# A change to a kernel

A Trainium2 kernel in raw Bass. Each change is traced through the code before it is run; then its result is given, and at the end why.

## The inputs

From the reference program:

~~~python
D_MODEL = 1024
BATCH = 1
SEQ = 256
DEPTH = 2
GRID_W = 64
CTX_LEN = 256
NA_HEAD_DIM = 64
NA_HEADS = (D_MODEL // 2) // NA_HEAD_DIM
NA_WIDTH = NA_HEADS * NA_HEAD_DIM
NA_KH = 8
NA_KW = 16
ML_HEAD_DIM = 128
ML_HEADS = (D_MODEL // 2) // ML_HEAD_DIM
ML_WIDTH = ML_HEADS * ML_HEAD_DIM
ML_CHUNK = 128
ML_GATE_CAP = 15.0
AB_IN_WIDTH = 3 * NA_WIDTH + 4 * ML_WIDTH + 4 * ML_HEADS
RW_HEAD_DIM = 64
RW_HEADS = D_MODEL // RW_HEAD_DIM
RW_DECAY_LORA = 64
RW_AAA_LORA = 64
RW_GATE_LORA = 160
RW_GN_EPS = 64e-5
D_FF = 4 * D_MODEL
ROPE_BASE = 10000.0
NORM_EPS = 1e-6
N_EVEN = (DEPTH + 1) // 2
N_ODD = DEPTH // 2
BLOCK = 128
D_FF_2 = 2816
EPS = 1e-6
SB_HEADS = 8
SB_HEAD_DIM = 64
SB_WIDTH = SB_HEADS * SB_HEAD_DIM
SG_GROUPS = 8
SG_GROUP_DIM = 64
SG_WIDTH = SG_GROUPS * SG_GROUP_DIM
SG_CHUNK = 128
EVEN_IN = 3 * SB_WIDTH + 2 * SG_WIDTH
EVEN_MIX = SB_WIDTH + SG_WIDTH
MLA_HEADS = 16
MLA_NOPE = 64
MLA_ROPE = 32
MLA_QK = MLA_NOPE + MLA_ROPE
MLA_V = 64
MLA_Q_LORA = 512
def setup_inputs(seed=0):
    out = dict(first_inputs(seed))
    for name, value in second_inputs(seed + 1).items():
        if name != "x":
            out[name + "_2"] = value
    return out
def setup_inputs(seed=0):
    import zlib
    import numpy as np
    out = dict(_drawn_inputs(seed))
    spreads = {}
    factors = {'na_q_norm': 8.0,
     'na_k_norm': 8.0,
     'na_rpb': 8.0,
     'ml_head_norm': 8.0,
     'rw_w1': 8.0,
     'rw_w2': 8.0,
     'rw_a0': 7.715,
     'rw_lnx_w': 6.427,
     'rw_lnx_b': 8.0,
     'ffn_pre_norm_2': 5.851,
     'mix_norm_2': 4.069,
     'sgu_ln_gain_2': 8.0,
     'sgu_ln_bias_2': 8.0,
     'mla_q_lora_gain_2': 8.0,
     'mla_kv_lora_gain_2': 8.0,
     'mla_q_gain_2': 8.0,
     'mla_k_gain_2': 8.0,
     'xmem_norm_2': 8.0,
     'xmem_mem_norm_2': 8.0,
     'xmem_q_gain_2': 8.0,
     'xmem_k_gain_2': 8.0,
     'ffn_post_norm_2': 7.003}
    for name, (base, spread) in spreads.items():
        noise = np.random.default_rng([zlib.crc32(name.encode()), seed]).standard_normal(out[name].shape)
        drawn = base * np.exp(spread * noise) if base else spread * noise
        out[name] = jnp.asarray(drawn.astype(out[name].dtype))
    for name, factor in factors.items():
        out[name] = (out[name] * factor).astype(out[name].dtype)
    return out
~~~

## The kernel

This version passes the check below. Parts that the changes do not touch are left out, as marked.

~~~python
from contextlib import ExitStack
import numpy as np
import concourse.bass as bass
from concourse import mybir
ALU = mybir.AluOpType
ACT = mybir.ActivationFunctionType
F32 = mybir.dt.float32
F32R = mybir.dt.float32r
I32 = mybir.dt.int32
AX = mybir.AxisListType
P = 128
T = 256
# ... lines 13 to 27 left out
    col, key = np.arange(P)[:, None] % GRID_W, np.arange(GRID_W)[None, :]
# ... lines 29 to 46 left out
        before = s64 > t64 if z == 0 else s64 < t64
# ... lines 48 to 81 left out
    def wait_ge(self, sem, value):
        if self.passed.get(sem.name, 0) < value:
            self.eng.wait_ge(sem, value)
            self.passed[sem.name] = value
def bidir_dual_stack(nc, a, out, scratch_mod, scratch_rpb, noted):
    const_at, n_const = constant_columns()
    with ExitStack() as ctx:
        def sb(name, shape, dt=F32):
            return ctx.enter_context(nc.sbuf_tensor(name, shape, dt))
# ... lines 91 to 95 left out
        def stage(side, name):
            stages[side.name] = name
# ... lines 98 to 102 left out
        def up(side, event=None):
            name = f"{stages[side.name]}_by_{side.name}"
            own[side.name] = (add(name, 1, event), count[name])
            return own[side.name][0], 1
        def landing(event):
            return add("landed_" + str(event).replace(" ", "_"), 16, ("dma", event))
        def latest(side):
            return own[side.name]
        def when(event):
            if noted is None:
                return sem("uncounted"), 1
            name, value = noted[event]
            return sem(name), value
        def also(event, same):
            now[event] = now[same]
        def bank(b, tile):
            last, tiles[b] = tiles.get(b), tile
            return (sem("setup_by_pe"), 0) if last is None else when(("read", last))
# ... lines 121 to 133 left out
        with ExitStack() as same_place:
            hT = same_place.enter_context(nc.sbuf_tensor("hT", [P, KT, 2 * T], F32))
            ring = same_place.enter_context(nc.sbuf_tensor("ring", [P, RING, SLAB], F32))
            arena = same_place.enter_context(nc.sbuf_tensor("arena", [P, ARENA], F32))
            sc = same_place.enter_context(nc.sbuf_tensor("sc", [P, 6, 512], F32))
# ... lines 139 to 240 left out
        AHEAD = {}
        for key, names, n in (("mlp0", mlp_slabs("mlp0"), 1), ("mlp0c", mlp_slabs("mlp0c"), 1),
                              ("mlp1", mlp_slabs("mlp1"), 1), ("pre0", ffn_slabs("pre0"), 1), ("sbg", sbg_slabs, 1),
                              ("mem0", mem_slabs(0), 1), ("post0", ffn_slabs("post0"), 1),
                              ("pre1", ffn_slabs("pre1"), 1), ("mem1", mem_slabs(1), 1),
                              ("post1", ffn_slabs("post1"), 1)):
# ... lines 247 to 264 left out
        def low_dve(dve, name, h):
            stage(dve, "split")
            k = slice(4 * h, min(4 * h + 4, slab_rows(name)))
            dve.wait_ge(*when(("high", name, h)))
            nc.vector.tensor_tensor(low_view(name)[:, k, :], raw_view(name)[:, k, :],
                                    high_view(name).bitcast(F32)[:, k, :], ALU.subtract)\
                .then_inc(*up(dve, ("low", name, h)))
# ... lines 272 to 316 left out
        def norm_act(act, key, src, needs=()):
# ... lines 318 to 397 left out
        def norm_tile_dve(dve, key, t):
            stage(dve, "norm")
            s = norm_stat(None, key)
            if key in PLUS and t == 0:
                layer, v, i = PLUS[key]
                nc.vector.tensor_scalar(plus_column(key), mcol(layer, v, i + 1), 1.0, None, ALU.add)\
                    .then_inc(*up(dve, (key, "scale")))
            dve.wait_ge(*when((key, "rstd", t)))
            for n in range(2):
                c = slice(512 * n, 512 * n + 512)
                nc.vector.tensor_scalar(norm_rows(key, t)[:, c], norm_tile(key, t)[:, c], s[:, 6 + t:7 + t], None,
                                        ALU.mult).then_inc(*up(dve, (key, "normed", t) if n else (key, "half normed", t)))
        def norm_turn_pe(pe, key):
            stage(pe, "norm")
# ... lines 412 to 423 left out
        def norm_out_act(act, key):
            stage(act, "norm")
# ... lines 426 to 429 left out
            for k in range(KT):
                b = k // 2
                if dest is None and b % 2 == 0:
# ... lines 433 to 435 left out
                to = hT[:, k, off:off + 256] if dest is None else dest[0][:, k, :]
                if shift is None:
# ... lines 438 to 440 left out
                if dest is not None:
                    ins.then_inc(*up(act, (key, "high", k)))
                else:
# ... lines 444 to 450 stand in the diff
            for k in range(KT):
# ... lines 452 to 457 stand in the diff
                    to = hT[:, k, off:off + 256]
                    if shift is None:
                        ins = nc.vector.tensor_scalar(to, src_, scale[:, k:k + 1], None, ALU.mult)
                    else:
                        ins = nc.vector.tensor_scalar(to, src_, scale[:, k:k + 1], shift[:, k:k + 1], ALU.mult, ALU.add)
                elif shift is None:
                    dve.wait_ge(*when((key, "high", 2 * b + 1)))
                    ins = nc.vector.scalar_tensor_tensor(dest[1][:, k, :], src_, scale[:, k:k + 1],
                                                         dest[0].bitcast(F32)[:, k, :], ALU.mult, ALU.subtract)
                else:
                    dve.wait_ge(*when((key, "high", 2 * b + 1)))
                    full = sc2[:, k % 2, 0:256]
                    nc.vector.tensor_scalar(full, src_, scale[:, k:k + 1], shift[:, k:k + 1], ALU.mult, ALU.add)\
                        .then_inc(*up(dve))
                    dve.wait_ge(*latest(dve))
                    ins = nc.vector.tensor_tensor(dest[1][:, k, :], full, dest[0].bitcast(F32)[:, k, :], ALU.subtract)
                ins.then_inc(*up(dve, ((key, "part"), k)))
                if k % 2:
                    also(("read", (key, b)), ((key, "part"), k))
            dve.wait_ge(*when((key, "turned", 3)))
        first_rows = {"L0a": sc[:, 0:4, :].rearrange("p (t a) b -> p t (a b)", t=2), "C0a": area(0, 2, 1024)}
        FIRST_BANKS = {"L0a": (4, 5, 6, 7), "C0a": (0, 1, 3, 4)}
        def first_rows_dve(dve):
            stage(dve, "norm")
# ... lines 482 to 487 left out
        def first_turn_pe(pe, key):
            stage(pe, "norm")
# ... lines 490 to 542 left out
        def rows_pe(pe, name, lhs, tiles, kt, n_total, banks, needs=(), only=None, each=None):
# ... lines 544 to 547 left out
            for n in range(0, n_total, 512):
# ... lines 549 to 553 left out
                for k0 in range(0, kt, 8):
                    s = slab(pe, (name, n // 512, k0 // 8))
                    nk = min(8, kt - k0)
                    for t, tile in enumerate(tiles):
                        if k0 == 0:
                            pe.wait_ge(*bank(where[t], (name, n // 512, tile)))
                        for k in range(nk):
                            if each is not None:
                                pe.wait_ge(*when((each, k0 + k)))
# ... lines 563 to 618 left out
        def bias_pool(pool):
            stage(pool, "bias")
            pool.wait_ge(*when(("dma", "rpb")))
# ... lines 622 to 624 left out
            pool.wait_ge(*when(("dma", "rpb rows")))
# ... lines 626 to 630 left out
            pool.wait_ge(*when(("dma", "bias")))
            pool.wait_ge(*when(("dma", "const rest")))
            nc.gpsimd.tensor_tensor(
                nab.rearrange("p a b c d -> p (a b c) d"),
                nab.rearrange("p a b c d -> p (a b c) d"),
                cst("window_add").unsqueeze(1).to_broadcast([P, 64, 64]), ALU.add).then_inc(*up(pool, "bias ready"))
            pool.wait_ge(*latest(pool))
        def setup_pe(pe):
            pe.wait_ge(*when(("dma", "const")))
            for i, (rows, ev) in enumerate(((ROWS_A, "vec_a"), (ROWS_B, "vec_b"))):
                pe.wait_ge(*when(("dma", ev)))
                pe.wait_ge(*bank(i, ("vec", i)))
                n = rows["rows"]
                nc.tensor.transpose(psum[:, i, 0:n], sc[0:n, i, 0:P], ident[0:n, 0:n]).then_inc(*up(pe, ("vec", "turned", i)))
# ... lines 645 to 658 left out
        def ada_matmuls(pe, part):
# ... lines 660 to 664 left out
            pe.wait_ge(*when(("dma", f"ada_b {part}")))
            pe.wait_ge(*when(("dma", "const")))
# ... lines 667 to 682 left out
        def fill(pe, queue, n):
            held = stages[pe.name]
            for _ in range(n):
                next(queue, None)
            stage(pe, held)
# ... lines 688 to 914 left out
        def att_pe(pe, key, units, needs=()):
# ... lines 916 to 923 left out
                    ins = nc.tensor.matmul(psum[:, i % 2, 0:u["keys"]], l, r, start=(j == 0), stop=(j == n - 1))
# ... lines 925 to 946 left out
        def pair_pe(pe, key, units, needs=(), queue=None, each=0):
            stage(pe, "att")
            for event in needs:
                pe.wait_ge(*when(event))
            def scores(n):
                for i in (2 * n, 2 * n + 1):
                    u = units[i]
                    pe.wait_ge(*bank(i % 2, (key, "s", i)))
                    (l, r), = u["qk"]
                    nc.tensor.matmul(psum[:, i % 2, 0:u["keys"]], l, r, start=True, stop=True)\
                        .then_inc(*up(pe, (key, "scores", i)))
            def values(n):
                nk = units[2 * n]["keys"] // P
                pe.wait_ge(*bank(4 + n % 2, (key, "o", n)))
                for i in (2 * n, 2 * n + 1):
                    pe.wait_ge(*when((key, "probsT", i)))
                for k in range(nk):
                    for i in (2 * n, 2 * n + 1):
                        (vs, part), = units[i]["v"]
                        ins = nc.tensor.matmul(psum[part:part + 64, 4 + n % 2, 0:P], vs(k),
                                               sc[:, 4 + i % 2, P * k:P * k + P], start=(k == 0), stop=(k == nk - 1))
                        if k == nk - 1:
                            ins.then_inc(*up(pe, (key, "out", i)))
            def turn(n):
                for i in (2 * n, 2 * n + 1):
                    u = units[i]
                    pe.wait_ge(*when((key, "probs", i)))
                    pe.wait_ge(*bank(2 + i % 2, (key, "t", i)))
                    for k in range(u["keys"] // P):
                        ins = nc.tensor.transpose(psum[:, 2 + i % 2, P * k:P * k + P], sc2[:, i % 2, P * k:P * k + P], ident)
                    ins.then_inc(*up(pe, (key, "turned", i)))
            pairs = len(units) // 2
            for n in range(pairs + 2):
                if n < pairs:
# ... lines 981 to 989 stand in the diff
                u = units[i]
                n, s, b = u["keys"], sc[:, i % 2, :], psum[:, i % 2, :]
# ... lines 992 to 997 left out
                if u["bias"] is None:
# ... lines 999 to 1002 left out
                else:
# ... lines 1004 to 1006 left out
                    for w, bias in u["bias"]:
                        if bias is None:
# ... lines 1009 to 1019 left out
            def normalise(i):
                u = units[i]
                n = u["keys"]
# ... lines 1023 to 1028 left out
                nc.vector.tensor_scalar(sc2[:, i % 2, 0:n], sc[:, 2 + i % 2, 0:n], ri, None, ALU.mult).then_inc(*up(dve, (key, "probs", i)))
# ... lines 1030 to 1045 left out
        def att_act(act, key, units, scale, needs=(), rows=None, after={}):
# ... lines 1047 to 1070 left out
            order = (exponent, None, probsT, out) if rows is not None else (exponent, None, probsT, None, out)
# ... lines 1072 to 1075 left out
        def att_probsT(act, key, units, i):
# ... lines 1077 to 1080 left out
            nc.scalar.copy(sc[:, 4 + i % 2, 0:n], psum[:, 2 + i % 2, 0:n]).then_inc(*up(act, (key, "probsT", i)))
# ... lines 1082 to 1152 left out
        mlW = (mlD, sc[:, 0:2, :])
# ... lines 1154 to 1159 left out
        def gates_act(act):
            stage(act, "gates")
            act.wait_ge(*when("gatecol"))
            act.wait_ge(*when(("dma", "rpb rows")))
# ... lines 1164 to 1182 left out
        def gates_dve(dve):
            stage(dve, "gates")
            dve.wait_ge(*when(("dma", "gate_b")))
# ... lines 1186 to 1191 left out
        def decay_dve(dve):
# ... lines 1193 to 1226 left out
            for z in range(2):
                last = 127 if z == 0 else 0
                nc.vector.tensor_tensor(chunked[2][:, z], chunked[0][:, z],
                                        chunked[1][:, z, :, last:last + 1].to_broadcast([4, 4, P]), ALU.subtract).then_inc(*up(dve))
                yield
                nc.vector.tensor_tensor(chunked[3][:, z], chunked[1][:, z],
                                        mst[0:4, z, 0:4].unsqueeze(2).to_broadcast([4, 4, P]), ALU.subtract).then_inc(*up(dve))
# ... lines 1234 to 1241 left out
        def decay_act(act):
# ... lines 1243 to 1249 left out
            nc.scalar.activation(ge[0:4], ge[0:4], ACT.Exp, scale=-1.0).then_inc(*up(act, "gate rows"))
            act.wait_ge(*latest(act))
            stage(act, "att")
        def decay_pe(pe):
            stage(pe, "decay")
            pe.wait_ge(*when("gate rows"))
            pe.wait_ge(*bank(1, "gate columns"))
# ... lines 1257 to 1267 left out
            ins.then_inc(*up(pe, "gate columns full"))
        def decay_out_dve(dve):
            dve.wait_ge(*when("gate columns full"))
            nc.vector.tensor_copy(sc2[:, 2, 0:160], psum[:, 1, 0:160]).then_inc(*up(dve, ("read", "gate columns")))
# ... lines 1272 to 1274 left out
        def rope_pool(pool):
# ... lines 1276 to 1280 left out
            for y in (qb, kb):
                for t in range(2):
# ... lines 1283 to 1286 left out
                    for c_ in range(2):
                        for j, (half_, w) in enumerate(((0, c), (1, s), (0, s), (1, c))):
                            nc.gpsimd.tensor_tensor(tmp[j][:, :, c_, :], v[:, :, c_, half_, :],
                                                           w[:, c_, :].unsqueeze(1).to_broadcast([P, 4, 32]), ALU.mult).then_inc(*up(pool))
# ... lines 1291 to 1310 left out
        def mlT_act(act):
            stage(act, "mlT")
            act.wait_ge(*when("gate columns full"))
# ... lines 1314 to 1331 left out
        def ml_pe(pe, queue):
# ... lines 1333 to 1336 left out
            for h in range(4):
                fill(pe, queue, 1)
                for j in range(4):
                    for z in range(2):
# ... lines 1341 to 1347 left out
                        nc.tensor.matmul(psum[:, b, 0:129], mlW[h % 2][:, z, s], vb[:, t, h, :], start=True, stop=True)
# ... lines 1349 to 1351 left out
                        if j:
                            pe.wait_ge(*when(("ml", "state", i, z)))
                            ins = nc.tensor.matmul(psum[:, b, 129:258], qbT[:, h, s], mlC[:, z, :], start=True, stop=True)
# ... lines 1355 to 1361 stand in the diff
            def decay(h, z):
                w = mlW[h % 2]
                act.wait_ge(*when(("ml", "M full", h, z)))
                if h >= 2:
                    act.wait_ge(*when(("ml", "P full", 4 * h - 5, z)))
                for t in range(4):
                    nc.scalar.activation(w[:, z, P * t:P * t + P], psum[:, 2 + z, P * t:P * t + P], ACT.Relu,
                                         bias=mlc[:, 0, z, t, h:h + 1], scale=-1.0).then_inc(*up(act, ("ml", "D", h, z)))
                also(("read", ("ml", "M", h, z)), ("ml", "D", h, z))
                act.wait_ge(*latest(act))
                nc.scalar.activation(w[:, z, :], w[:, z, :], ACT.Exp, scale=-1.0).then_inc(*up(act, ("ml", "E", h, z)))
                act.wait_ge(*latest(act))
            act.wait_ge(*when("minus i"))
            for z in range(2):
                decay(0, z)
            cat_high_act(act)
            stage(act, "ml")
            for h in range(4):
                for j in range(4):
                    for z in range(2):
# ... lines 1382 to 1387 left out
                        if j:
                            nc.scalar.activation(mlY[:, z, :], psum[:, b, 129:258], ACT.Copy, scale=mlc[:, 2, z, t, h:h + 1])\
                                .then_inc(*up(act, ("ml", "inter", i, z)))
# ... lines 1391 to 1400 stand in the diff
            pool.wait_ge(*when("v ones"))
            pool.wait_ge(*when(("read", "gate columns")))
            pool.wait_ge(*when(("roped", 1)))
# ... lines 1404 to 1415 stand in the diff
                        pool.wait_ge(*when(("ml", "P full", i - 4, z)))
                    nc.gpsimd.tensor_scalar(mlK[:, z, P * t:P * t + P], kb[:, t, P * h:P * h + P],
                                            mlc[:, 1, z, t, h:h + 1], None, ALU.mult).then_inc(*up(pool, ("ml", "K", i, z)))
        def ml_dve(dve):
# ... lines 1420 to 1436 left out
                    nc.vector.tensor_scalar(hs[:, t, h, :], y, den, None, ALU.mult).then_inc(*up(dve, ("ml", "sum", i, z)))
# ... lines 1438 to 1440 left out
            def weights(h, z):
                w = mlW[h % 2][:, z, :]
                dve.wait_ge(*when(("ml", "masked", h, z)))
                dve.wait_ge(*when(("ml", "S full", h)))
                nc.vector.tensor_tensor(w, psum[:, 1, :], w, ALU.mult).then_inc(*up(dve, ("ml", "W", h, z)))
# ... lines 1446 to 1449 left out
            last = None
            for h in range(4):
# ... lines 1452 to 1460 stand in the diff
                        elif j < 3:
                            nc.vector.scalar_tensor_tensor(mlC[:, z, :], mlC[:, z, :], dec[:, h, z, t:t + 1],
                                                           psum[:, b, 258:387], ALU.mult, ALU.add).then_inc(*up(dve, ("ml", "state", i + 1, z)))
                        if last is not None:
# ... lines 1465 to 1467 left out
                            weights(h + 1, j - 2)
                for k in ((0,), (1, 2), (3,), ())[h]:
# ... lines 1470 to 1476 stand in the diff
                nc.vector.tensor_tensor(sc[:, t % 2, :].rearrange("p (h d) -> p h d", h=4), hs[:, t], hs[:, t],
                                               ALU.mult).then_inc(*up(dve))
                dve.wait_ge(*latest(dve))
                nc.vector.tensor_reduce(stat[:, 16 + 4 * t:20 + 4 * t],
                                               sc[:, t % 2, :].rearrange("p (h d) -> p h d", h=4), AX.X, ALU.add).then_inc(*up(dve, ("merge", "squares")))
                dve.wait_ge(*latest(dve))
            dve.wait_ge(*when(("merge", "rstd")))
            for t in range(4):
                nc.vector.tensor_tensor(hs[:, t], hs[:, t],
                                               stat[:, 16 + 4 * t:20 + 4 * t].unsqueeze(2).to_broadcast([P, 4, P]), ALU.mult).then_inc(*up(dve))
# ... lines 1487 to 1521 left out
        def gated_rows_dve(dve, name, tiles, banks, gates, tags, norm={}, split=None):
            stage(dve, "gated")
            for event in [("dma", tag) for tag in tags]:
                dve.wait_ge(*when(event))
            for n in range(2):
                for i, t in enumerate(tiles):
                    gated_row_dve(dve, name, n, t, rows_bank(name, n, i, tiles, banks), gates)
                    if split is not None and i == 0:
                        low_dve(dve, split, n)
                    if n and t in norm:
                        norm_tile_dve(dve, norm[t], t % 2)
        def gated_row_dve(dve, name, n, t, b, gates):
            stage(dve, "gated")
            dve.wait_ge(*when((name, "full", n, t)))
            dst = (x if t < 2 else cx)[:, t % 2, 512 * n:512 * n + 512]
            tmp = sc2[:, 0, :]
            nc.vector.tensor_tensor(tmp, psum[:, b, :], gates[t // 2][:, 512 * n:512 * n + 512], ALU.mult).then_inc(*up(dve, ("read", (name, n, t))))
            dve.wait_ge(*latest(dve))
            nc.vector.tensor_tensor(dst, dst, tmp, ALU.add).then_inc(*up(dve, (name, "added", n, t)))
            dve.wait_ge(*latest(dve))
# ... lines 1542 to 1556 left out
        def ab_out_high_act(act, n, h):
            stage(act, "ab_out split")
            act.wait_ge(*when(("slab", slab_at[("ab_out", n, 0)])))
            act.wait_ge(*when("gate columns full"))
            if (n, h) == (1, 0):
                act.wait_ge(*when(("ml", "M full", 3, 1)))
            if (n, h) == (1, 1):
                act.wait_ge(*when(("ml", "W", 3, 1)))
            nc.scalar.copy(ab_out_high[n, h], ab_out_half(raw_view, n, h)).then_inc(*up(act, ("ab_out high", n, h)))
        def ab_out_low_dve(dve, n, h):
            stage(dve, "ab_out split")
            dve.wait_ge(*when(("ab_out high", n, h)))
            nc.vector.tensor_tensor(ab_out_half(low_view, n, h), ab_out_half(raw_view, n, h),
                                    ab_out_high[n, h].bitcast(F32), ALU.subtract).then_inc(*up(dve, ("ab_out low", n, h)))
# ... lines 1571 to 1838 left out
        def gate_pe(pe):
            pe.wait_ge(*when(("sig g", 1)))
            pe.wait_ge(*when(("dma", "g2a")))
            pe.wait_ge(*when(("dma", "g2b")))
# ... lines 1843 to 1985 left out
        def prep_pe(pe, f, tick):
# ... lines 1987 to 1989 left out
            if f == 0 and tick == EARLY - TICKS:
                pe.wait_ge(*when(("dma", "w2")))
                pe.wait_ge(*when(("dma", "a2")))
# ... lines 1993 to 2019 left out
        def prep_act(act, f, tick):
# ... lines 2021 to 2041 left out
            if tick in (0, 1):
                act.wait_ge(*latest(act))
                t = tmp_[tick]
                nc.scalar.activation(t[0], t[0], ACT.Exp, scale=-1.0).then_inc(*up(act, ("decay sigmoid", f, tick)))
# ... lines 2046 to 2048 left out
            if tick in (3, 6):
                z = tick // 6
                act.wait_ge(*when(("decay sums", f, z)))
# ... lines 2052 to 2057 left out
        def prep_dve(dve, f, tick):
# ... lines 2059 to 2076 left out
            if tick in (1, 4):
# ... lines 2078 to 2080 left out
                dve.wait_ge(*when(("decay sigmoid", f, z)))
                nc.vector.tensor_tensor_scan(v(t[3]), chunk_start, v(t[0]), 0.0, ALU.mult, ALU.add)\
                    .then_inc(*up(dve, ("scanned", f, z)))
            if tick in (2, 5):
# ... lines 2085 to 2087 left out
                nc.vector.tensor_tensor(t[2], t[3], t[0], ALU.subtract).then_inc(*up(dve, ("decay sums", f, z)))
            if tick in (3, 6):
# ... lines 2090 to 2093 left out
                nc.vector.tensor_scalar(Kh[f % 2][z], tmp_[z][1], colr("k_a", f), one_ka[:, f:f + 1], ALU.mult, ALU.add)\
                    .then_inc(*up(dve, ("rate", "keys", f, z)))
            if tick in (5, 7):
                z = tick // 7
                dve.wait_ge(*when(("rate", "keys", f, z)))
                nc.vector.tensor_tensor(Kh[f % 2][z], Kh[f % 2][z], kT[:, f, :], ALU.mult).then_inc(*up(dve, ("keys", f, z)))
# ... lines 2100 to 2102 left out
            if tick == 8:
                dve.wait_ge(*when(("keys", f, 1)))
# ... lines 2105 to 2114 left out
            if tick in (10, 15):
                z = tick // 15
                if f == 1 and z:
                    dve.wait_ge(*when(("dma", "VS")))
# ... lines 2119 to 2153 left out
        def near_dve(dve, f, tick):
# ... lines 2155 to 2157 left out
            if tick in NEAR_TICK:
# ... lines 2159 to 2161 left out
                nc.vector.tensor_tensor(B[1][z], ab, blocks_of(cst(f"ab{z}")[:, 0:64]), ALU.mult)\
                    .then_inc(*up(dve, ("near", "masked", f, z)))
# ... lines 2164 to 2166 left out
            if tick - 1 in NEAR_TICK:
                z = NEAR_TICK.index(tick - 1)
                dve.wait_ge(*when(("near", "masked", f, z)))
# ... lines 2170 to 2260 left out
        def walk_pe(pe, f, hop):
# ... lines 2262 to 2264 left out
            if f == 0 and hop == 0:
                pe.wait_ge(*when(("dma", "VS")))
# ... lines 2267 to 2408 left out
        gates_r = (sc[:, 2:4, :].rearrange("p a b -> p (a b)"),)
# ... lines 2410 to 2459 left out
        def readout_pe(pe, f):
# ... lines 2461 to 2471 left out
                    ins = nc.tensor.matmul(psum[h, 4, 256 + 64 * c:320 + 64 * c], bonus[h, c, :],
                                           cst("eye64")[h, :], start=True, stop=True)
# ... lines 2474 to 2480 stand in the diff
                if k == 0:
                    pe.wait_ge(*bank(2 * n + t, ("rw_o", n, t)))
# ... lines 2483 to 2485 left out
                if k == 7:
                    ins.then_inc(*up(pe, ("rw_o", "full", n, t)))
                    if t:
                        also(("used", slab_at[("rw_o", n, 0)]), ("rw_o", "full", n, t))
# ... lines 2490 to 2497 left out
        def add_rows_dve(dve, name, banks, scale, split=(), norm=None):
            halves = [(slab_name, h) for slab_name in split for h in range(2)]
            cut = len(halves) - (1 if split and split[-1][0] != name else 0)
            stage(dve, "add")
            for n in range(2):
                for i in range(2):
# ... lines 2504 to 2508 left out
                    if (n, i) == (1, 0):
                        for slab_name, h in halves[cut:]:
                            low_dve(dve, slab_name, h)
                    if n and norm is not None:
                        norm_tile_dve(dve, norm, i)
# ... lines 2514 to 2555 left out
        def swiglu_dve(dve, key, following=(), norm=None):
# ... lines 2557 to 2602 left out
        def even_in_pe(pe):
# ... lines 2604 to 2622 left out
            pe.wait_ge(*when(("dma", "sgu w")))
# ... lines 2624 to 2646 left out
        def even_gate_dve(dve):
# ... lines 2648 to 2654 left out
            for b in range(2):
                dve.wait_ge(*when(("ewT", "full", b)))
                nc.vector.tensor_tensor(ewT[:, 4 * b:4 * b + 4, :],
                                               psum[:, b, :].rearrange("p (g t) -> p g t", g=4),
                                               cst("st_fwd").unsqueeze(1).to_broadcast([P, 4, P]), ALU.mult).then_inc(*up(dve, ("read", ("ewT", b))))
# ... lines 2660 to 2662 left out
            dve.wait_ge(*when(("dma", "ln gain")))
            dve.wait_ge(*when(("dma", "ln bias")))
# ... lines 2665 to 2685 left out
            low_dve(dve, memory_slabs[1], 0)
# ... lines 2687 to 2693 left out
                                                          eu[:, t, c], ALU.add, ALU.mult).then_inc(*up(dve, ("gated", t)))
                also(("read", ("mixed", t)), ("gated", t))
            for t in range(2):
                dve.wait_ge(*when(("gated", "turned", t)))
                nc.vector.tensor_copy(hT[:, 4:8, P * t:P * t + P],
                                             psum[:, 4 + t, :].rearrange("p (f t) -> p f t", f=4)).then_inc(*up(dve, ("read", ("gatedT", t))))
            low_dve(dve, memory_slabs[1], 1)
        def even_gate_pe(pe, queue):
            stage(pe, "even")
            fill(pe, queue, 16)
            pe.wait_ge(*when("g normed"))
# ... lines 2705 to 2711 left out
            fill(pe, queue, 4)
# ... lines 2713 to 2718 left out
        sb_units = []
        for f in range(4):
            for qt, h in ((0, 2 * f), (0, 2 * f + 1), (1, 2 * f), (1, 2 * f + 1)):
                r = head_rows(h)
                sb_units.append(dict(keys=P * (qt + 1), qk=[(eq[r, f, P * qt:P * qt + P], ek[r, f, 0:P * (qt + 1)])],
                                     v=[(lambda k, h=h: ev[:, k, 64 * h:64 * h + 64], r.start)],
                                     both=hT[:, f, P * qt:P * qt + P]))
        def stick_act(act):
            stage(act, "stick")
            act.wait_ge(*when(("sbg_in", "full", 4, 1)))
            def sigmoids(i):
                n = sb_units[i]["keys"]
                act.wait_ge(*when(("sb", "scores", i)))
                if i >= 2:
                    act.wait_ge(*when(("sb", "probs", i - 2)))
                else:
                    act.wait_ge(*when(("sb", "end column", i)))
                nc.scalar.activation(sc[:, i % 2, 0:n], psum[:, i % 2, 0:n], ACT.Sigmoid, scale=-0.125)\
                    .then_inc(*up(act, ("sb", "stay", i)))
                nc.scalar.activation(sc[:, 2 + i % 2, 0:n], psum[:, i % 2, 0:n], ACT.Sigmoid, scale=0.125)\
                    .then_inc(*up(act, ("sb", "stop", i)))
                also(("read", ("sb", "s", i)), ("sb", "stop", i))
            def out(i):
                pair_out(act, "sb", sb_units, i)
# ... lines 2743 to 2747 left out
                for name, first in ((("xkv0", 2, 0), 0), (("xkv0", 3, 0), 5), (("sbg_out", 0, 0), 10)):
                    if i in (first, first + 1):
                        high_act(act, name, (i - first,))
                        stage(act, "stick")
            for step, i in unit_tick(16, sigmoids, None, lambda i: att_probsT(act, "sb", sb_units, i), None, out):
                step(i)
        def stick_dve(dve):
            stage(dve, "stick")
            for i in range(2):
                n = sb_units[i]["keys"]
                nc.vector.memset(sc[:, i, n:n + 1], 1.0).then_inc(*up(dve, ("sb", "end column", i)))
            for i in range(16):
                n, stay, stop, w = sb_units[i]["keys"], sc[:, i % 2, :], sc[:, 2 + i % 2, :], sc2[:, i % 2, :]
                d = slice(n - P, n)
                dve.wait_ge(*when(("sb", "stay", i)))
                nc.vector.tensor_tensor(stay[:, d], stay[:, d], cst("st_fwd"), ALU.max).then_inc(*up(dve))
                dve.wait_ge(*latest(dve))
# ... lines 2765 to 2767 left out
                dve.wait_ge(*when(("sb", "stop", i)))
                if i >= 2:
                    dve.wait_ge(*when(("sb", "turned", i - 2)))
                nc.vector.tensor_tensor(w[:, 0:n], stop[:, 0:n], stay[:, 1:n + 1], ALU.mult).then_inc(*up(dve))
                dve.wait_ge(*latest(dve))
                nc.vector.tensor_tensor(w[:, d], w[:, d], cst("strict"), ALU.mult).then_inc(*up(dve, ("sb", "probs", i)))
# ... lines 2774 to 2780 left out
                for name, first in ((("xkv0", 2, 0), 4), (("xkv0", 3, 0), 9), (("sbg_out", 0, 0), 14)):
                    if i in (first, first + 1):
                        low_dve(dve, name, i - first)
                stage(dve, "stick")
# ... lines 2785 to 2804 left out
        def rstd_pool(pool, v, width, before, event, eps=EPS):
# ... lines 2806 to 2818 left out
        def angles_dve(dve):
            stage(dve, "angles")
            dve.wait_ge(*when(("dma", "positions")))
# ... lines 2822 to 2903 left out
        def mla_dve(dve):
# ... lines 2905 to 2927 left out
            for y in range(2):
                v = (mq, mk)[y]
                for t in range(2):
# ... lines 2931 to 2933 left out
                    else:
# ... lines 2935 to 2938 left out
                        nc.vector.tensor_copy(mk[:, t, :, 64:96],
                                                     ckv[:, t, 256:288].unsqueeze(1).to_broadcast([P, 16, 32])).then_inc(*up(dve))
# ... lines 2941 to 2947 left out
            dve.wait_ge(*when(("dma", "q_gain")))
            dve.wait_ge(*when(("dma", "k_gain")))
# ... lines 2950 to 2993 left out
        def mem_load(pool):
            pool.wait_ge(*when(("y normed", 7)))
            nc.gpsimd.dma_start(cx[:, :, :], a["mem_2"][0].rearrange("(t p) d -> p t d", p=P))\
                .then_inc(landing("mem"), 16)
        mem_high = (area(10240, 4, 256, rounded=True), area(7168, 4, 256, rounded=True))
        def mem_high_act(act):
            stage(act, "mem")
            for half_ in range(2):
                act.wait_ge(*when(("read", ("xm0", 2 * half_ + 1))))
                nc.scalar.copy(mem_high[half_], hT[:, 4 * half_:4 * half_ + 4, 256:512]).then_inc(*up(act, ("mem high", half_)))
        def mem_low_dve(dve):
            stage(dve, "mem")
            for half_ in range(2):
                rows = slice(4 * half_, 4 * half_ + 4)
                dve.wait_ge(*when(("mem high", half_)))
                nc.vector.tensor_tensor(hT_parts[:, rows, 256:512], hT[:, rows, 256:512], mem_high[half_].bitcast(F32),
                                        ALU.subtract).then_inc(*up(dve, ("mem low", half_)))
        def mem_matmuls(pe, l):
            for n in range(4):
                w = (f"xkv{l}", n, 0)
                for i in range(2):
                    for k in range(KT):
# ... lines 3016 to 3024 left out
                        else:
                            pe.wait_ge(*when(("mem low", k // 4)))
# ... lines 3027 to 3053 left out
        def mem_norm_dve(dve, l, y):
# ... lines 3055 to 3064 left out
            for t in range(2):
                nc.vector.tensor_tensor(v[:, t], v[:, t], stat[:, at + 4 * t:at + 4 * t + 4].unsqueeze(2)
                                        .to_broadcast([P, 4, 256]), ALU.mult).then_inc(*up(dve, (f"x normed {l}", y, t)))
# ... lines 3068 to 3142 left out
        def _(eng):
# ... lines 3144 to 3158 left out
            fill(pe, ada[2], 1)
            ada_turn_pe(pe, 1, 2)
            ada_sum_pe(pe, 1, 3)
            fill(pe, ada[2], 2)
# ... lines 3163 to 3165 left out
            fill(pe, ada[2], 4)
# ... lines 3167 to 3180 left out
            rw_o = rw_o_matmuls(pe)
            for f in range(9):
                slot_pe(pe, f, rw_o)
            readout_pe(pe, 7)
            fill(pe, rw_o, 5)
            norm_turn_pe(pe, "L1m")
            mlp_pe(pe, "mlp1", x_parts, (0, 1), "L1m")
            norm_turn_pe(pe, "pre0")
            swiglu_pe(pe, "pre0")
            norm_turn_pe(pe, "mix0")
# ... lines 3191 to 3197 stand in the diff
            rows3_pe(pe, "xq0", q_parts, KT, D, [4, 5, 6, 7], key="xx0")
            mem_turn_pe(pe, 0, 1)
# ... lines 3200 to 3206 left out
            mla_pe(pe, mem[1])
            pair_pe(pe, "mla", mla_units, [("read", ("mlaT", 15))], mem[1], 2)
# ... lines 3209 to 3218 left out
        def _(eng):
# ... lines 3220 to 3222 left out
            norm_act(act, "L0a", x, [("dma", "x")])
            norm_act(act, "C0a", cx, [("dma", "ctx")])
# ... lines 3225 to 3237 left out
            ab_out_high_act(act, 1, 0)
            merge_act(act)
            ada_sum_act(act, 2, 2)
            ab_out_high_act(act, 1, 1)
# ... lines 3242 to 3264 left out
            for tick in range(EARLY, TICKS):
                prep_act(act, 1, tick - TICKS)
            for f in range(9):
# ... lines 3268 to 3275 stand in the diff
            high_ahead(act, "pre0")
            for n in range(2):
# ... lines 3278 to 3336 left out
        def _(eng):
# ... lines 3338 to 3356 left out
            for half_ in range(2):
                ab_out_low_dve(dve, 1, half_)
            for tag in ("gate a0", "gate a1"):
                dve.wait_ge(*when(("dma", tag)))
            for t in range(4):
                gated_row_dve(dve, "ab_out", 0, t, ab_out_bank[0][t], gates_a)
            low_slabs(dve, AHEAD["mlp0"])
            for t in range(2):
                gated_row_dve(dve, "ab_out", 1, t, ab_out_bank[1][t], gates_a)
                norm_tile_dve(dve, "L0m", t)
            norm_out_dve(dve, "L0m")
            for t in (2, 3):
                gated_row_dve(dve, "ab_out", 1, t, ab_out_bank[1][t], gates_a)
                norm_tile_dve(dve, "C0m", t - 2)
            mlp_dve(dve, "mlp0", AHEAD["mlp0c"])
            gated_rows_dve(dve, "mlp0_down", (0, 1), UP_BANKS, gates_m, ("gate m0", "gate m1"), {0: "L1a", 1: "L1a"})
# ... lines 3373 to 3378 left out
                prep_dve(dve, 0, tick)
                prep_dve(dve, 1, tick - TICKS)
            for f in range(9):
# ... lines 3382 to 3392 stand in the diff
            norm_out_dve(dve, "pre0")
            swiglu_dve(dve, "pre0", AHEAD["sbg"], "mix0")
            norm_out_dve(dve, "mix0")
# ... lines 3396 to 3398 left out
            add_rows_dve(dve, "sbg_out", [4, 5, 6, 7], 1.0, AHEAD["mem0"], "xx0")
            norm_out_dve(dve, "xx0")
# ... lines 3401 to 3405 left out
            add_rows_dve(dve, "xo0", [4, 5, 6, 7], 1.0, AHEAD["post0"], "post0")
            norm_out_dve(dve, "post0")
            swiglu_dve(dve, "post0", AHEAD["pre1"], "pre1")
            norm_out_dve(dve, "pre1")
            swiglu_dve(dve, "pre1", (), "mix1")
            norm_out_dve(dve, "mix1")
# ... lines 3412 to 3416 left out
            low_slabs(dve, AHEAD["mem1"])
            add_rows_dve(dve, "mla_out", [4, 5, 6, 7], 1.0, norm="xx1")
            norm_out_dve(dve, "xx1")
# ... lines 3420 to 3428 left out
        def _(eng):
# ... lines 3430 to 3441 left out
            pool.wait_ge(*when(("dma", "mod 1")))
            pool.wait_ge(*when(("dma", "mod 2")))
# ... lines 3444 to 3470 left out
            pool.wait_ge(*when(("L1m", "normed", 0)))
# ... lines 3472 to 3526 left out
~~~

## The check

Each version is built for the chip and then run in the instruction-level simulator with its race detector on. The run must end, and the outputs must be finite and agree with the reference within bounds. A version can fail by a data race, a semaphore race, a deadlock, NaN or inf, wrong values, a read of memory that it has not written, or a refusal by the build. The simulator fills memory that was never written with NaN and refuses most reads of bytes that still belong to an earlier tile.

## Change 1, to the kernel above

~~~diff
--- before.py
+++ after.py
@@ -444,7 +444,7 @@
                     ins.then_inc(*up(act, ((key, "part"), k)))
                     if k % 2:
                         also(("read", (key, b)), ((key, "part"), k))
-        def norm_out_dve(dve, key):
+        def norm_out_dve(dve, key, split=None):
             stage(dve, "norm")
             scale, shift, dest = norm_form(key)
             off = 256 if key[0] == "C" else 0
@@ -452,6 +452,9 @@
                 b = k // 2
                 if dest is None and b % 2:
                     continue
+                if k == 4 and split is not None:
+                    low_dve(dve, split, 1)
+                    stage(dve, "norm")
                 src_ = psum[:, norm_bank(key, b), 256 * (k % 2):256 * (k % 2) + 256]
                 if dest is None:
                     dve.wait_ge(*when((key, "turned", b)))
@@ -981,9 +984,11 @@
                     scores(n)
                 if n >= 2:
                     values(n - 2)
-                    fill(pe, queue, each)
+                    fill(pe, queue, each - each // 2)
                 if 1 <= n <= pairs:
                     turn(n - 1)
+                if n >= 2:
+                    fill(pe, queue, each // 2)
         def att_dve(dve, key, units, scale, probs=True, after_first=(), mem_after={}, rows=None, between=None):
             stage(dve, "att")
             def maximum(i):
@@ -1355,7 +1360,7 @@
                         ins.then_inc(*up(pe, ("ml", "P full", i, z)))
                         if z:
                             fill(pe, queue, 1)
-                    if j == 1 and h < 3:
+                    if j == 0 and h < 3:
                         ml_scores_pe(pe, h + 1)
         def ml_act(act):
             stage(act, "ml")
@@ -1391,10 +1396,10 @@
                             act.wait_ge(*latest(act))
                         nc.scalar.activation(stat[:, 130 + z:131 + z], psum[:, b, 128:129], ACT.Abs,
                                              bias=mlY[:, z, 128:129] if j else 0.0).then_inc(*up(act, ("ml", "size", i, z)))
-                        if j in (1, 2) and z and h < 3:
-                            decay(h + 1, j - 1)
-                    if h == 3 and j < 2:
-                        ab_out_high_act(act, 0, j)
+                        if j in (0, 1) and z and h < 3:
+                            decay(h + 1, j)
+                    if h == 3 and j > 1:
+                        ab_out_high_act(act, 0, j - 2)
                         stage(act, "ml")
         def ml_pool(pool):
             stage(pool, "ml")
@@ -1404,12 +1409,11 @@
             mask = (cst("st_fwd"), cst("st_bwd"))
             for i in range(16):
                 h, j = divmod(i, 4)
-                if j == 0:
-                    for z in range(2):
-                        w = mlW[h % 2][:, z, :].rearrange("p (t s) -> p t s", t=4)
-                        pool.wait_ge(*when(("ml", "E", h, z)))
-                        nc.gpsimd.tensor_tensor(w, w, mask[z].unsqueeze(1).to_broadcast([P, 4, P]), ALU.mult)\
-                            .then_inc(*up(pool, ("ml", "masked", h, z)))
+                if j < 2:
+                    w = mlW[h % 2][:, j, :].rearrange("p (t s) -> p t s", t=4)
+                    pool.wait_ge(*when(("ml", "E", h, j)))
+                    nc.gpsimd.tensor_tensor(w, w, mask[j].unsqueeze(1).to_broadcast([P, 4, P]), ALU.mult)\
+                        .then_inc(*up(pool, ("ml", "masked", h, j)))
                 for z in range(2 if j < 3 else 0):
                     t = ORDER[z][j]
                     if h:
@@ -1452,9 +1456,6 @@
                 for j in range(4):
                     for z in range(2):
                         t, i, b = ORDER[z][j], 4 * h + j, 4 + z + 2 * (j % 2)
-                        if h == 3 and z == 0 and j >= 2:
-                            ab_out_low_dve(dve, 0, j - 2)
-                            stage(dve, "ml")
                         dve.wait_ge(*when(("ml", "P full", i, z)))
                         if j == 0:
                             nc.vector.tensor_copy(mlC[:, z, :], psum[:, b, 258:387]).then_inc(*up(dve, ("ml", "state", i + 1, z)))
@@ -1470,7 +1471,9 @@
                     cat_low_dve(dve, k)
                 stage(dve, "ml")
             rest(*last)
-            dve.wait_ge(*latest(dve))
+            for half_ in range(2):
+                ab_out_low_dve(dve, 0, half_)
+            stage(dve, "ml")
         def merge_dve(dve):
             stage(dve, "merge")
             for t in range(4):
@@ -2474,7 +2477,7 @@
             ins.then_inc(*up(pe, ("y turned", f)))
         def rw_o_matmuls(pe):
             order = [(n, k, t) for n in range(2) for k in range(6) for t in range(2)]
-            order += [(n, k, t) for k in (6, 7) for n in range(2) for t in range(2)]
+            order += [(n, 6, t) for n in range(2) for t in range(2)] + [(n, 7, t) for t in range(2) for n in range(2)]
             for n, k, t in order:
                 stage(pe, "rows")
                 s = slab(pe, ("rw_o", n, 0))
@@ -3191,7 +3194,8 @@
             even_in_pe(pe)
             mem = [mem_matmuls(pe, l) for l in range(2)]
             even_gate_pe(pe, mem[0])
-            pair_pe(pe, "sb", sb_units, (), mem[0], 6)
+            fill(pe, mem[0], 6)
+            pair_pe(pe, "sb", sb_units, (), mem[0], 5)
             rows3_pe(pe, "sbg_out", out_parts, KT, D, [4, 5, 6, 7], key="sbg_out")
             mem_turn_pe(pe, 0, 0)
             norm_turn_pe(pe, "xx0")
@@ -3268,8 +3272,8 @@
                 slot_act(act, f)
             act.wait_ge(*when(("rw gated", 7)))
             high_ahead(act, "mlp1")
-            for n in range(2):
-                for t in range(2):
+            for t in range(2):
+                for n in range(2):
                     squares_act(act, "L1m", "rw_o", n, t)
             norm_out_act(act, "L1m")
             mlp_act(act, "mlp1")
@@ -3382,11 +3386,14 @@
                 slot_dve(dve, f)
             for step in range(9):
                 readout_dve(dve, 7, step)
-            gated_rows_dve(dve, "rw_o", range(2), [0, 1, 2, 3], gates_r, ("gate r",), {0: "L1m"})
+            dve.wait_ge(*when(("dma", "gate r")))
+            for t in range(2):
+                for n in range(2):
+                    gated_row_dve(dve, "rw_o", n, t, 2 * n + t, gates_r)
+            norm_tile_dve(dve, "L1m", 0)
+            norm_tile_dve(dve, "L1m", 1)
             low_dve(dve, AHEAD["mlp1"][0], 0)
-            norm_tile_dve(dve, "L1m", 1)
-            low_dve(dve, AHEAD["mlp1"][0], 1)
-            norm_out_dve(dve, "L1m")
+            norm_out_dve(dve, "L1m", AHEAD["mlp1"][0])
             mlp_dve(dve, "mlp1")
             gated_rows_dve(dve, "mlp1_down", range(2), [4, 5, 6, 7], gates_m, ("gate n",), {0: "pre0", 1: "pre0"},
                            AHEAD["pre0"][0])
~~~

### Trace

1. Hunks, in order.
 - `norm_out_dve` gains `split`: at k == 4 it runs `low_dve(dve, split, 1)` and sets the stage back to "norm".
 - `pair_pe` splits its fill into `each - each // 2` before `turn` and `each // 2` after it.
 - `ml_pe` issues `ml_scores_pe(h + 1)` at j == 0 instead of 1 (PSUM banks 1, 2, 3).
 - `ml_act` moves `decay(h + 1, z)` from j = 1, 2 to j = 0, 1, and `ab_out_high_act(0, .)` from j = 0, 1 to j = 2, 3 of h = 3.
 - `ml_pool` masks z = j at j = 0, 1 (`mlW`).
 - `ml_dve` loses both `ab_out_low_dve(0, .)` calls inside the loop. After `rest(*last)`, the line `dve.wait_ge(*latest(dve))` is replaced by two `ab_out_low_dve` calls.
 - `rw_o_matmuls` reorders k = 7 by tile.
 - The "sb" call fills 6 beforehand and then 5 per pair.
 - ACT squares for "L1m" run t outer. The DVE rw_o section runs rows t outer, then both norm tiles, then half 0 of the low slab, with half 1 inside `norm_out_dve`.

2. `norm_out_dve`: can k == 4 be skipped by the `continue`? At k = 4, b = 2 and b % 2 = 0, so `dest is None and b % 2` is false and the split runs once. `low_dve` waits for `("high", name, 1)`. ACT issues `high_ahead(act, "mlp1")` before the "L1m" squares, so that wait does not depend on the norm. The stage is put back before the next `up`.

3. `pair_pe`: for "mla", each = 2 gives 1 + 1. For each = 0 both ranges are empty, so `next(None)` is never called. `fill` restores the stage it held.
 - For "sb", could the extra fills wait on a slab split too early? Supposing one yield per k (the yields are left out), 16 + 4 + 6 = 26 steps come before the first pair, and slab n = 2 starts at step 32.
 - At loop n = 2 steps 26 to 30 run; at n = 3 step 32 falls in the first fill and wants `low_dve` at DVE i = 4.
 - DVE i = 4 needs the sigmoids of unit 4 (scores issued at n = 2) and `("sb", "turned", 2)` (`turn(1)` at n = 2). ACT's high half comes with out(0), whose values ran at n = 2. Nothing there needs `turn(2)`, so no cycle is shown.
 - Slab 3 at step 48 falls at n = 6, where low i = 9 needs units already turned. No cycle there either.

4. `ml_pe` scores at j == 0. First trip h = 0: bank 1 is refilled with S(1) after W(0, z) read it. The P matmuls of j = 0 already use both W(0, z) as stationary operands, and the wait through `bank` is on the recorded read. Banks 2 and 3 were read by D(0, z). ACT's `decay(1, 0)` then finds "M full" (1, 0) produced at PE's j = 0, before j = 1.
 - Middle trip: `decay(2, z)` writes `mlW[0]` and waits `("ml", "P full", 4*2 - 5 = 3, z)`, the last use of head 0. It is issued in h = 1, so P full 3 is already behind it. Last: `decay(3, z)` waits P full 7 from h = 2. Ordered.

5. `ml_pool`: at i = 4h it masks z = 0 and then makes K with a wait for P full 4h - 4; at i = 4h + 1 it masks z = 1. DVE `weights(h, 1)` runs in head h - 1 at j = 3 and waits `("ml", "masked", h, 1)`. K(h, 0) and K(h, 1) need P full of only 4h - 4 and, for z = 1's mask, nothing later than 4h - 3, so DVE at i = 4h - 1 can proceed. No cycle.

6. `ml_act` and the moved lows: ACT's highs come after j = 2 and j = 3 of h = 3, and DVE's lows come after its whole loop. Could PE need those lows inside `ml_pe`? The queue passed there is not printed, so nothing can be concluded from it.

7. The removed wait. The tail of `ml_dve` is now `rest(*last)`, then `ab_out_low_dve(dve, 0, 0)`, then `(0, 1)`, then `stage(dve, "ml")`.
 - The last `rest` is for h = 3, j = 3, z = 1, i = 15. Its printed form writes `hs[:, t, h, :]` and increments `("ml", "sum", i, z)`; the other branch is left out.
 - `merge_dve` opens with `stage(dve, "merge")`, `for t in range(4)` and `tensor_tensor(sc[:, t % 2, :]..., hs[:, t], hs[:, t], ALU.mult)`. It has no wait ahead of that read. By t = 3 at the latest, the loop reads the slice the last `rest` wrote.

8. Do the two lows supply the order? Each waits `when(("ab_out high", 0, h))`, an ACT event. ACT issues high (0, 1) after `("ml", "size", 15, 1)`, which comes before DVE's last sum, and the printed waits of `ab_out_high_act` for n = 0 are the slab and "gate columns full". Neither follows the sum. The lows increment their own semaphore, "ab_out split_by_dve", and nobody on DVE waits for it there either.

9. Does queue order on VectorE cover it? The Trainium skill's Vector engine page says the drain does not make a same-engine read-after-write safe. It does note that one intervening DVE op removed the stale read on the chip, but that is a timing observation and not a semaphore edge.
 - This kernel waits for its own events even with other DVE ops in between: `dve.wait_ge(*when(("near", "masked", f, z)))` a tick later, and `("rate", "keys", f, z)` two ticks later.
 - For t = 0 the first read comes before any merge wait. The later `latest(dve)` waits are on merge increments, after that read. If `ORDER[1]` runs backwards, the last sum is at t = 0 itself. The driver lines between `ml_dve` and `merge_dve` are left out; only a wait or an explicit drain there could close it.

10. rw_o: order k = 7 gives (t 0: n 0, 1), then (t 1: n 0, 1). "full" events are still one per (n, t), and "used" is recorded at t = 1, the last use of each slab. `gated_row_dve` uses bank 2n + t as [0, 1, 2, 3] did, ends in a wait on `latest`, and the "gate r" wait is kept. `norm_tile_dve` waits rstd. ACT squares follow the same t-outer order. Closed.

11. Ranking: the only open place is the lost wait between the last `rest` write of `hs` and the first `merge_dve` read, a same-engine read-after-write without a semaphore. The build and progress look sound. The forecast is that the race detector reports it on `hs`, with the hidden driver lines as the remaining doubt.

Verdict before the run: it fails with a data race (chance of passing: 17 in 100).

### Result

The version failed with a data race.

~~~text
RaceCondition: Single-core race (core 0)
READ(arena) without proper synchronization with prior op WRITE(arena) which is DVE instruction #437, but this READ is only synchronized with DVE instructions through #436.
Prior Instruction I-24954 : DVE TensorScalarPtr wait:S[ml_by_dve]>=159 out=[dt.float32@arena_set+4480:[[23588, 128], [1, 128]]] in=[dt.float32@sc2_set+768:[[1536, 128], [1, 128]], dt.float32@stat_set+129:[[256, 128], [1, 1]], dt.float32@arena_set+4480:[[23588, 128], [1, 128]]] op0=AluOpType.mult reverse0=False op1=AluOpType.add reverse1=False apply_transpose=False is_tensor_scalar_addr=False is_scalar_tensor_tensor=True is_tensor_tensor_scan=False negate_second_output=False  update:S[ml_by_dve]++1
Current Instruction I-24959 : DVE TensorTensor out=[dt.float32@sc_set:[[3072, 128], [1, 512]]] in=[dt.float32@arena_set+4096:[[23588, 128], [1, 512]], dt.float32@arena_set+4096:[[23588, 128], [1, 512]]] op=AluOpType.mult  update:S[merge_by_dve]++1
~~~

## Trying a fix

Step 7 found it: the prior write at `arena_set+4480` (4096 + 3·128) is head 3's part of the 512 elements `merge_dve` reads from 4096, synchronized only through #436. A repair can wait on `rest`'s own increment, before the lows change what `latest(dve)` returns.

~~~diff
--- before.py
+++ after.py
@@ -1472,4 +1472,5 @@
                 stage(dve, "ml")
             rest(*last)
+            dve.wait_ge(*latest(dve))
             for half_ in range(2):
                 ab_out_low_dve(dve, 0, half_)
~~~

The restored wait counts the last `ml_by_dve` increment, so #437 is complete before the first `merge_dve` read, and the lows stay after the loop. The awaited write is already issued, so no new cycle arises. The remaining risk is a second fault hidden behind this one: the lows now have no wait before merging starts to write `sc`, and the later "sb" and rw_o changes have not yet been reached by the run. Chance of passing: 80 in 100.

The patched version passed the check.

The pass confirms the cause: one wait on `rest`'s own increment, placed before the lows, cures the race and no second fault was hidden (the patched version was not run on a chip). Every line of change 1 stays except its removal of this wait. The patch gives up only the chance for the two lows to be issued before the last sum completes. The place before the lows is not needed: a wait on the same increment, kept by its own event and placed after the lows and ahead of the first `merge_dve` read, would supply the same order. That form was not tried. The other hunks passed together, and none was tested alone.

## Why change 1 failed

The rule behind the message: a DVE read needs a wait or an explicit drain that covers the prior DVE write. Before the change the closing `dve.wait_ge(*latest(dve))` of `ml_dve` supplied it for `merge_dve`. The lows wait on ACT's "ab_out high" events, which do not follow the sum, and nobody on DVE waits for the lows' own increments before the read, so they order nothing here.

On a chip (not run), the Vector engine page says the drain does not make a same-engine read-after-write safe, but one intervening DVE op removed the stale read when measured. Two `tensor_tensor` subtractions stand between the pair here, so stale data is unlikely and the objection is chiefly the checker's. That measurement is no ordering guarantee.

The trace in hindsight. The trace's forecast was right, and by the real cause. Steps 7 and 8 decided it, and both hold.

One detail of step 9 is too wide: `("rate", "keys", f, z)` is awaited two ticks later only for z = 0 (tick 3 to tick 5); for z = 1 it is one tick later (tick 6 to tick 7).

The result settles step 9's conditional: the write is at t = 0, so `ORDER[1]` does end at t = 0. No left-out driver line closed the pair. Step 6, left open on the unprinted queue, and step 3, which supposed one yield per k, rested on lines not shown, as did step 4's `bank` wait inside `ml_scores_pe`. The patched version keeps all those changes and ran to its end in the simulator.

To carry over. When a trailing wait on an engine's own latest event is replaced by other work, find the next instruction on that engine that reads the last write, and check that some wait still covers that write; waits on another engine's earlier events do not.
